# A change to a kernel

A Trainium2 kernel in Tile. Each change is traced through the code before it is run; then its result is given, and at the end why.

## The inputs

From the reference program:

~~~python
D_MODEL = 2048
BATCH = 1
SEQ = 256
DEPTH = 2
CHUNK = 64
N_EVEN = (DEPTH + 1) // 2
N_ODD = DEPTH // 2
NORM_EPS = 1e-6
RWKV_WIDTH = D_MODEL // 2
RWKV_HEAD = 64
RWKV_HEADS = RWKV_WIDTH // RWKV_HEAD
DECAY_LORA = max(32, int(round(1.8 * D_MODEL ** 0.5 / 32)) * 32)
AAA_LORA = max(32, int(round(1.8 * D_MODEL ** 0.5 / 32)) * 32)
GATE_LORA = max(32, int(round(0.6 * D_MODEL ** 0.8 / 32)) * 32)
RWKV_LN_EPS = 64e-5
RWKV_PROJ = 3 * RWKV_WIDTH + DECAY_LORA + AAA_LORA + GATE_LORA
SSM_WIDTH = D_MODEL // 2
SSM_HEAD = 64
SSM_HEADS = SSM_WIDTH // SSM_HEAD
SSM_STATE = 128
SSM_GROUPS = 2
SSM_CONV = 4
SSM_CONV_CH = SSM_WIDTH + 2 * SSM_GROUPS * SSM_STATE
SSM_PROJ = SSM_WIDTH + SSM_CONV_CH + SSM_HEADS
IN_AB = RWKV_PROJ + SSM_PROJ
MIX_AB = RWKV_WIDTH + SSM_WIDTH
ATT_HEADS = 16
ATT_HEAD = D_MODEL // ATT_HEADS
LEFT_CHUNKS = 8
BAND = (LEFT_CHUNKS + 1) * CHUNK
REL_PAST_CLIP = 256
REL_FUTURE = CHUNK - 1
REL_BUCKETS = REL_PAST_CLIP + REL_FUTURE + 1
~~~

The reference program's inputs, by name, type and shape:

~~~text
x: float32 [1, 256, 2048]
norm_g: float32 [2, 4, 2048]
w_in_ab: float32 [1, 2048, 6096]
rwkv_mu: float32 [1, 3520]
rwkv_w0: float32 [1, 1024]
rwkv_w2: float32 [1, 96, 1024]
rwkv_a0: float32 [1, 1024]
rwkv_a2: float32 [1, 96, 1024]
rwkv_g2: float32 [1, 256, 1024]
rwkv_k_k: float32 [1, 1024]
rwkv_k_a: float32 [1, 1024]
rwkv_r_k: float32 [1, 16, 64]
rwkv_ln_w: float32 [1, 1024]
rwkv_ln_b: float32 [1, 1024]
ssm_conv_w: float32 [1, 4, 1536]
ssm_conv_b: float32 [1, 1536]
ssm_dt_bias: float32 [1, 16]
ssm_A_log: float32 [1, 16]
ssm_D: float32 [1, 16]
ssm_norm_w: float32 [1, 1024]
w_out_ab: float32 [1, 2048, 2048]
w_qkv: float32 [1, 2048, 6144]
attn_rel_bias: float32 [1, 16, 320]
w_out_c: float32 [1, 2048, 2048]
ffn_w_gate: float32 [2, 2048, 5632]
ffn_w_up: float32 [2, 2048, 5632]
ffn_w_down: float32 [2, 5632, 2048]
~~~

## The kernel

This version passes the check below. Parts that the changes do not touch are left out, as marked.

~~~python
import math
from contextlib import ExitStack
import numpy as np
import concourse.bass as bass
import concourse.tile as tile
from concourse import mybir
from concourse._compat import with_exitstack
F32 = mybir.dt.float32
F32R = mybir.dt.float32r
AF = mybir.ActivationFunctionType
ALU = mybir.AluOpType
AX = mybir.AxisListType
PSUM = bass.MemoryType.PSUM
P = 128
T = 256
D = 2048
KT = D // P
DFF = 5632
NFF = DFF // 512
EPS = 1e-6
PRI_STREAM = 4000
PRI_NORM = 8000
PRI_EVAC = 9000
HEAD, TAIL = 8, 6
PRI_FIRST = 100000
LN_EPS = 64e-5
CW = math.exp(-0.5)
C_ID, C_BLK, C_AA, C_SCAN, C_TRI, C_GT = 0, 128, 256, 384, 640, 768
NCONST = 896
_PF = {}
# ... lines 31 to 37 left out
NPF = _n
N_MU = 28
R_DTB, R_ALOG, R_D, R_G = 0, 16, 32, 48
NROW = 48 + 4 * D
def _consts():
    c = np.zeros((P, NCONST), np.float32)
    i = np.arange(P)
    c[:, C_ID:C_ID + 128] = np.eye(P)
    c[:, C_BLK:C_BLK + 128] = (i[:, None] // 64) == (i[None, :] // 64)
    ii, tt = i[:, None] % 64, i[None, :] % 64
    c[:, C_AA:C_AA + 128] = np.where(i[None, :] < 64, ii < tt, ii <= tt)
    c[:, C_SCAN:C_SCAN + 256] = (np.arange(256) % 64 != 0)[None, :]
    c[:, C_TRI:C_TRI + 128] = i[:, None] <= i[None, :]
    c[:, C_GT:C_GT + 128] = i[:, None] > i[None, :]
    return c
def _units(w):
    k, n = w.shape
    return np.ascontiguousarray(w.reshape(k // 256, 2, P, n // 512, 512).transpose(3, 0, 2, 1, 4))
def _lay_out(x, norm_g, w_in_ab, rwkv_mu, rwkv_w0, rwkv_w2, rwkv_a0, rwkv_a2, rwkv_g2, rwkv_k_k,
             rwkv_k_a, rwkv_r_k, rwkv_ln_w, rwkv_ln_b, ssm_conv_w, ssm_conv_b, ssm_dt_bias, ssm_A_log,
             ssm_D, ssm_norm_w, w_out_ab, w_qkv, attn_rel_bias, w_out_c, ffn_w_gate, ffn_w_up,
             ffn_w_down):
    arr = {}
    arr["x"] = np.ascontiguousarray(x[0])
    w = w_in_ab[0]
    pieces = [w[:, 3072:3520], w[:, 6080:6096], np.zeros((D, 48), w.dtype)]
    for hf in range(2):
        for base in (1024, 0, 2048):
            pieces.append(w[:, base + 512 * hf:base + 512 * hf + 512])
    pieces += [w[:, 5568:6080], w[:, 4544:5568], w[:, 3520:4544]]
    arr["w_in"] = _units(np.concatenate(pieces, axis=1))
    arr["w_oab"] = _units(w_out_ab[0])
    q, k, v = (w_qkv[0][:, i * D:(i + 1) * D].reshape(D, 4, 512) for i in range(3))
    arr["w_qkv"] = _units(np.stack([q, k, v], axis=2).reshape(D, 3 * D))
    arr["w_oc"] = _units(w_out_c[0])
    for l in range(2):
        g = ffn_w_gate[l].reshape(D, NFF, 512)
        u = ffn_w_up[l].reshape(D, NFF, 512)
        arr[f"w_gu{l}"] = _units(np.stack([g, u], axis=2).reshape(D, 2 * DFF))
        arr[f"w_dn{l}"] = _units(ffn_w_down[l])
    pf = np.zeros((P, NPF), np.float32)
    def put(name, vec):
        vec = vec.reshape(-1, P).T
        pf[:, _PF[name]:_PF[name] + vec.shape[1]] = vec
    mu = rwkv_mu[0]
    pf[:96, _PF["mu_wc"]] = mu[3072:3168]
    pf[:96, _PF["mu_ac"]] = mu[3168:3264]
    put("mu_gc", mu[3264:3520])
    put("mu_r", mu[0:1024])
    put("mu_k", mu[1024:2048])
    put("mu_v", mu[2048:3072])
    put("w0", rwkv_w0[0])
    put("a0", rwkv_a0[0])
    put("k_k", rwkv_k_k[0])
    put("k_a", rwkv_k_a[0])
    put("r_k", rwkv_r_k[0].reshape(-1))
    put("ln_w", rwkv_ln_w[0])
    put("ln_b", rwkv_ln_b[0])
    put("norm_w", ssm_norm_w[0])
    order = np.r_[1024:1536, 0:1024]
    cw = ssm_conv_w[0][:, order]
    pf[:, _PF["conv_w"]:_PF["conv_w"] + 48] = cw.reshape(4, 12, P).transpose(2, 1, 0).reshape(P, 48)
    put("conv_b", ssm_conv_b[0][order])
    put("g00", norm_g[0, 0])
    put("g02", norm_g[0, 2])
    put("g10", norm_g[1, 0])
    put("g12", norm_g[1, 2])
    arr["pf"] = pf
    arr["rows"] = np.concatenate([ssm_dt_bias[0], ssm_A_log[0], ssm_D[0], norm_g[0, 1], norm_g[0, 3],
                                  norm_g[1, 1], norm_g[1, 3]])[None, :].astype(np.float32)
    arr["w2"] = np.ascontiguousarray(rwkv_w2[0])
    arr["a2"] = np.ascontiguousarray(rwkv_a2[0])
    arr["g2"] = np.ascontiguousarray(rwkv_g2[0].reshape(2, P, 2, 512).transpose(2, 1, 0, 3))
    qp = np.arange(P)[:, None]
    b = attn_rel_bias[0]
    bias = np.empty((16, P, 384), np.float32)
    for tau, (c0, nk) in enumerate(((0, 128), (128, 256))):
        qq = qp + 128 * tau
        kk = np.arange(nk)[None, :]
        rel = np.clip(qq - kk, -63, 256) + 63
        seen = kk < (qq // 64 + 1) * 64
        bias[:, :, c0:c0 + nk] = np.where(seen[None], b[:, rel], np.float32(-1e30))
    arr["bias"] = np.ascontiguousarray(bias.reshape(4, 4, P, 384).transpose(0, 2, 1, 3))
    arr["cst"] = _consts()
    return arr
@with_exitstack
def encoder_body(ctx: ExitStack, tc: tile.TileContext, A):
    nc = tc.nc
    act, dve, pool, pe = nc.scalar, nc.vector, nc.gpsimd, nc.tensor
    inv = dve
    cst = ctx.enter_context(tc.tile_pool(name="cst", bufs=1))
    wpool = ctx.enter_context(tc.tile_pool(name="wpool", bufs=5))
    ring = [wpool]
    turn = [0]
    S = ctx.enter_context(tc.tile_pool(name="S", bufs=12))
    sm = ctx.enter_context(tc.tile_pool(name="sm", bufs=2))
    pad_sm = sm.tile([P, 16], F32, tag="pad", name="pad_sm", bufs=1)
    pmm = ctx.enter_context(tc.tile_pool(name="pmm", bufs=4, space=PSUM))
    pra = ctx.enter_context(tc.tile_pool(name="pra", bufs=2, space=PSUM))
    psa = ctx.enter_context(tc.tile_pool(name="psa", bufs=2, space=PSUM))
    out_dst = A["out"].rearrange("(t p) (n j) -> p n t j", p=P, j=512)
    x_src = A["x"].rearrange("(t p) (n j) -> p n t j", p=P, j=512)
    def load_x(pool_, tag):
        tiles = []
        for n in range(4):
            t = pool_.tile([P, 2, 512], F32, tag=tag, name=f"x_{tag}_{n}")
            act.dma_start(t, x_src[:, n])
            tiles.append(t)
        return tiles
    warm = S.tile([P, 256], F32, tag="S", name="warm")
    pool.memset(warm, 0.5)
    cc = cst.tile([P, NCONST], F32, name="cc")
    pf = cst.tile([P, NPF], F32, name="pf")
    x_in = [S.tile([P, 2, 512], F32, tag="S", name=f"x_in_{n}") for n in range(4)]
    first = []
    evacs = []
    with tc.high_priority(offset=PRI_FIRST):
        nc.sync.dma_start(cc[:, 0:128], A["cst"][:, 0:128])
        nc.sync.dma_start(pf, A["pf"])
        last = None
        for kind, n in (("x", 0), ("w", 0), ("w", 1), ("x", 1), ("w", 2), ("w", 3), ("x", 2), ("x", 3)):
            with tc.issue_after(last.ins) if last is not None else ExitStack():
                if kind == "x":
                    last = nc.sync.dma_start(x_in[n], x_src[:, n])
                else:
                    raw = wpool.tile([P, 2, 512], F32, tag="raw", name=f"raw_first_{n}", bufs=4)
                    last = nc.sync.dma_start(raw, A["w_in"][0, n])
                    first.append(raw)
        act.dma_start(cc[:, 128:NCONST], A["cst"][:, 128:NCONST])
        ps = psa.tile([P, 512], F32, tag="sa", name="warm_ps")
        for i in range(4):
            pe.matmul(ps[:, 0:256], lhsT=warm[:, 0:128], rhs=warm, start=True, stop=True)
    ident = cc[:, C_ID:C_ID + 128]
    blk = cc[:, C_BLK:C_BLK + 128]
    mask_aa = cc[:, C_AA:C_AA + 128]
    scan_m = cc[:, C_SCAN:C_SCAN + 256]
    tri = cc[:, C_TRI:C_TRI + 128]
    gt = cc[:, C_GT:C_GT + 128]
    def col(name, i=0, rows=P):
        return pf[:rows, _PF[name] + i:_PF[name] + i + 1]
    rows = cst.tile([P, 48], F32, name="rows")
    act.dma_start(rows, A["rows"][0:1, 0:48].partition_broadcast(P))
    om = cst.tile([P, N_MU], F32, name="om")
    dve.tensor_scalar(om, pf[:, 0:N_MU], -1.0, 1.0, op0=ALU.mult, op1=ALU.add)
    hw0 = cst.tile([P, 16], F32, name="hw0")
    dve.tensor_scalar(hw0, pf[:, _PF["w0"]:_PF["w0"] + 16], 0.5, None, op0=ALU.mult)
    hka = cst.tile([P, 8], F32, name="hka")
    dve.tensor_scalar(hka, pf[:, _PF["k_a"]:_PF["k_a"] + 8], 0.5, None, op0=ALU.mult)
    oka = cst.tile([P, 8], F32, name="oka")
    dve.tensor_scalar(oka, hka, -1.0, 1.0, op0=ALU.mult, op1=ALU.add)
    ncw = cst.tile([P, 1], F32, name="ncw")
    pool.memset(ncw, -0.5 * CW)
    hcv = cst.tile([P, 60], F32, name="hcv")
    dve.tensor_scalar(hcv, pf[:, _PF["conv_w"]:_PF["conv_w"] + 60], 0.5, None, op0=ALU.mult)
    def stream(wname, n, nk):
        src = A[wname]
        for u in range(nk // 2):
            with tc.high_priority(offset=PRI_STREAM):
                if first:
                    raw = first.pop(0)
                else:
                    raw = wpool.tile([P, 2, 512], F32, tag="raw", name=f"raw_{wname}_{n}_{u}", bufs=4)
                    nc.sync.dma_start(raw, src[n, u])
                pair = []
                for h in range(2):
                    wp = ring[turn[0] % len(ring)]
                    turn[0] += 1
                    hi = wp.tile([P, 512], F32R, tag="hi", name=f"hi_{wname}_{n}_{u}_{h}")
                    lo = wp.tile([P, 512], F32R, tag="lo", name=f"lo_{wname}_{n}_{u}_{h}")
                    with tc.issue_after(evacs[u].ins) if wname == "w_in" and n == 0 else ExitStack():
                        act.copy(hi, raw[:, h, :])
                    dve.tensor_tensor(lo, raw[:, h, :], hi.bitcast(F32), op=ALU.subtract)
                    pair.append((hi, lo))
            yield from pair
    def mm_chunk(wname, n, st, width=512, head=0, tail=0):
        nk = 4 * len(st)
        ps = [pmm.tile([P, 512], F32, tag="mm", name=f"mm_{wname}_{n}_{t}") for t in range(2)]
        held = []
        for kt, (hi, lo) in enumerate(stream(wname, n, nk)):
            held.append((kt, hi, lo))
            if head - 1 <= kt < nk - tail or kt == nk - 1:
                for t in range(2):
                    for k_, h_, l_ in held:
                        sh, sl = st[k_ // 4]
                        xh = sh[:, k_ % 4, t * P:(t + 1) * P]
                        xl = sl[:, k_ % 4, t * P:(t + 1) * P]
                        o = ps[t][:, :width]
                        pe.matmul(o, lhsT=xh, rhs=h_[:, :width], start=k_ == 0, stop=False)
                        pe.matmul(o, lhsT=xh, rhs=l_[:, :width], start=False, stop=False)
                        pe.matmul(o, lhsT=xl, rhs=h_[:, :width], start=False, stop=k_ == nk - 1)
                held = []
        return ps
    def rsqrt_mean(ssum, n, eps, tag, shape):
        v = sm.tile(shape, F32, tag="rs_" + tag, name="rs_" + tag)
        dve.tensor_scalar(v, ssum, 1.0 / n, eps, op0=ALU.mult, op1=ALU.add)
        act.activation(v, v, AF.Sqrt)
        dve.reciprocal(v, v)
        return v
    def split_evac(ps, sh, sl, kts, g):
        for i, kt in enumerate(kts):
            gc = g(kt)
            last = act.activation(sh[:, kt % 4, :], ps[:, i, :], AF.Copy, scale=gc)
            dve.scalar_tensor_tensor(sl[:, kt % 4, :], ps[:, i, :], gc, sh[:, kt % 4, :].bitcast(F32),
                                     op0=ALU.mult, op1=ALU.subtract)
        return last
    def pre_norm(xt, gname, tag):
        st = [(S.tile([P, 4, T], F32R, tag="S", name=f"sh_{tag}_{n}"),
               S.tile([P, 4, T], F32R, tag="S", name=f"sl_{tag}_{n}")) for n in range(4)]
        evacs.clear()
        split = 0 if tag == "in" else 2
        for t in range(2):
            for n in range(split):
                sh, sl = st[n]
                with tc.high_priority(offset=PRI_EVAC):
                    ps = psa.tile([P, 4, P], F32, tag="sa", name=f"ph_{tag}_{n}_{t}")
                    for i in range(4):
                        pe.transpose(ps[:, i, :], xt[n][:, t, i * P:(i + 1) * P], ident)
                    for i in range(4):
                        gc = col(gname, 4 * n + i)
                        xh = sh[:, i, t * P:(t + 1) * P]
                        last = act.activation(xh, ps[:, i, :], AF.Copy, scale=gc)
                        dve.scalar_tensor_tensor(sl[:, i, t * P:(t + 1) * P], ps[:, i, :], gc, xh.bitcast(F32),
                                                 op0=ALU.mult, op1=ALU.subtract)
        for n in range(split, 4):
            sh, sl = st[n]
            with tc.high_priority(offset=PRI_NORM):
                for hh in range(2):
                    ps = psa.tile([P, 2, T], F32, tag="sa", name=f"pn_{tag}_{n}_{hh}")
                    for t in range(2):
                        for i in range(2):
                            c0 = (2 * hh + i) * P
                            pe.transpose(ps[:, i, t * P:(t + 1) * P], xt[n][:, t, c0:c0 + P], ident)
                    last = split_evac(ps, sh, sl, [4 * n + 2 * hh, 4 * n + 2 * hh + 1], lambda kt: col(gname, kt))
                    evacs.append(last)
        ssq = sm.tile([P, 2, 4], F32, tag="ssq", name=f"ssq_{tag}")
        for n in range(4):
            for t in range(2):
                junk = sm.tile([P, 512], mybir.dt.bfloat16, tag="junk", name=f"junk_{tag}_{n}_{t}", bufs=1)
                with tc.issue_after(last.ins):
                    act.activation(junk, xt[n][:, t, :], AF.Square, accum_out=ssq[:, t, n:n + 1])
        ssum = sm.tile([P, 2], F32, tag="ssum", name=f"ssum_{tag}")
        dve.tensor_reduce(ssum, ssq, axis=AX.X, op=ALU.add)
        return st, rsqrt_mean(ssum, D, EPS, "pre", [P, 2])
    def out_norm(wname, st, grow, xres, tag, last=False):
        ssq = sm.tile([P, 2, 4], F32, tag="ssq", name=f"ssq_{tag}")
        part = sm.tile([P, 2], F32, tag="part", name=f"part_{tag}")
        rs = sm.tile([P, 2], F32, tag="rs_post", name=f"rs_{tag}")
        mg = []
        for n in range(4):
            gb = sm.tile([P, 512], F32, tag="gb", name=f"gb_{tag}_{n}", bufs=1)
            r0 = R_G + grow * D + n * 512
            pool.dma_start(gb, A["rows"][0:1, r0:r0 + 512].partition_broadcast(P))
            ps = mm_chunk(wname, n, st, tail=TAIL if n == 3 else 0)
            m = S.tile([P, 2, 512], F32, tag="S", name=f"m_{tag}_{n}")
            mg.append(m)
            with tc.high_priority(offset=PRI_NORM):
                for t in range(2):
                    junk = sm.tile([P, 512], mybir.dt.bfloat16, tag="junk", name=f"junk_{tag}_{n}_{t}", bufs=1)
                    act.activation(junk, ps[t], AF.Square, accum_out=ssq[:, t, n:n + 1])
                    if n == 3:
                        act.activation(rs[:, t:t + 1], ssq[:, t, 3:4], AF.Sqrt, scale=1.0 / D, bias=part[:, t:t + 1])
                        dve.tensor_tensor(m[:, t, :], ps[t], gb, op=ALU.mult)
                        dve.reciprocal(rs[:, t:t + 1], rs[:, t:t + 1])
                        for j in range(4):
                            dve.scalar_tensor_tensor(mg[j][:, t, :], mg[j][:, t, :], rs[:, t:t + 1], xres[j][:, t, :],
                                                     op0=ALU.mult, op1=ALU.add)
                            if last:
                                nc.sync.dma_start(out_dst[:, j, t], mg[j][:, t, :])
                    else:
                        dve.tensor_tensor(m[:, t, :], ps[t], gb, op=ALU.mult)
                if n == 0:
                    d = sm.tile([P, 1], F32, tag="pre", name=f"pre_{tag}")
                    act.activation(d, ssq[:, 0, 0:1], AF.Sqrt)
                if n == 2:
                    dve.tensor_reduce(part, ssq[:, :, 0:3], axis=AX.X, op=ALU.add)
                    dve.tensor_scalar(part, part, 1.0 / D, EPS, op0=ALU.mult, op1=ALU.add)
        return mg
    def ffn(l, xt):
        st, rs = pre_norm(xt, f"g{l}2", f"f{l}")
        with ExitStack() as mx:
            hp = mx.enter_context(tc.tile_pool(name=f"ff{l}", bufs=2 * NFF, reuse_waits="tile"))
            hid = []
            for j in range(NFF):
                pg = mm_chunk(f"w_gu{l}", 2 * j, st, head=HEAD if j == 0 else 0)
                sg = hp.tile([P, 2, 512], F32, tag="sg", name=f"sg_{l}_{j}", bufs=2)
                for t in range(2):
# ... lines 324 to 328 left out
                sh = hp.tile([P, 4, T], F32R, tag="hid", name=f"hh_{l}_{j}")
                sl = hp.tile([P, 4, T], F32R, tag="hid", name=f"hl_{l}_{j}")
                for hh in range(2):
                    ps = psa.tile([P, 2, T], F32, tag="sa", name=f"ht_{l}_{j}_{hh}")
                    for i in range(2):
                        for t in range(2):
                            c0 = (2 * hh + i) * P
                            pe.transpose(ps[:, i, t * P:(t + 1) * P], sg[:, t, c0:c0 + P], ident)
                    act.copy(sh[:, 2 * hh:2 * hh + 2, :], ps)
                    dve.tensor_tensor(sl[:, 2 * hh:2 * hh + 2, :], ps, sh[:, 2 * hh:2 * hh + 2, :].bitcast(F32),
                                      op=ALU.subtract)
                hid.append((sh, sl))
            return out_norm(f"w_dn{l}", hid, 2 * l + 1, xt, f"fo{l}", last=l == 1)
    def mixer0(xt):
        st, rs = pre_norm(xt, "g00", "in")
        hrs = sm.tile([P, 2], F32, tag="hrs", name="hrs")
        dve.tensor_scalar(hrs, rs, 0.5, None, op0=ALU.mult)
        with ExitStack() as mx:
            R = mx.enter_context(tc.tile_pool(name="R", bufs=9, reuse_waits="tile"))
            R1 = mx.enter_context(tc.tile_pool(name="R1", bufs=1, reuse_waits="tile"))
            R2 = mx.enter_context(tc.tile_pool(name="R2", bufs=2, reuse_waits="tile"))
            M = mx.enter_context(tc.tile_pool(name="M", bufs=4, reuse_waits="tile"))
            def r4(name, dt=F32, shape=(P, 4, T)):
                return R.tile(list(shape), dt, tag="r4", name=name)
            def m4(name, shape):
                return M.tile(list(shape), F32, tag="m4", name=name)
            def proj(n, width=512):
                ps = mm_chunk("w_in", n, st, width)
                tm = R2.tile([P, 2, 512], F32, tag="tm", name=f"tm_{n}")
                for t in range(2):
                    act.activation(tm[:, t, :width], ps[t][:, :width], AF.Copy, scale=rs[:, t:t + 1])
                return tm
            def tr2(tm, c0s, width=P, name=""):
                ps = psa.tile([P, 2, T], F32, tag="sa", name=f"tr_{name}")
                for i, c0 in enumerate(c0s):
                    for t in range(2):
                        pe.transpose(ps[:width, i, t * P:(t + 1) * P], tm[:, t, c0:c0 + width], ident)
                return ps
            def shift_mix(ps, out, mi, n=P):
                act.activation(out, ps, AF.Copy, scale=om[:n, mi:mi + 1])
                dve.scalar_tensor_tensor(out[:, 1:T], ps[:, 0:T - 1], pf[:n, mi:mi + 1], out[:, 1:T],
                                         op0=ALU.mult, op1=ALU.add)
            tm0 = proj(0, 464)
            wa = R1.tile([96, 2, T], F32, tag="wa", name="wa")
# ... lines 373 to 376 left out
            sg = R1.tile([P, 2, T], F32, tag="sgc", name="sgc")
# ... lines 378 to 382 left out
            dt = R1.tile([P, 2, 16], F32, tag="dt", name="dt")
            adt = R1.tile([P, 2, 16], F32, tag="adt", name="adt")
            e1 = sm.tile([P, 2, 16], F32, tag="e1", name="e1")
            e2 = sm.tile([P, 2, 16], F32, tag="e2", name="e2")
            e3 = sm.tile([P, 2, 16], F32, tag="e3", name="e3")
            nA = sm.tile([P, 16], F32, tag="nA", name="nA")
            def rowbc(r0):
                return rows[:, None, r0:r0 + 16].broadcast_to([P, 2, 16])
# ... lines 391 to 406 left out
            def c64(ap):
                return ap.rearrange("p q (c t) -> p (q c) t", t=64)
            yst = []
            def rwkv_half(hf):
                f0 = 4 * hf
                w2 = R1.tile([96, 2, 512], F32, tag="wg", name=f"w2_{hf}")
# ... lines 413 to 416 left out
                bkv = R1.tile([P, 16, 192], F32, tag="bkv", name=f"bkv{hf}")
                for which in range(3):
                    tm = proj(1 + 3 * hf + which)
                    for q2 in range(2):
                        ps = tr2(tm, [256 * q2, 256 * q2 + 128], P, f"{which}{hf}{q2}")
                        for i in range(2):
# ... lines 423 to 425 left out
                            elif which == 1:
                                shift_mix(ps[:, i, :], r[:, q, :], _PF["mu_r"] + f0 + q)
                            else:
                                mi = _PF["mu_v"] + f0 + q
                                mu = pf[:, mi:mi + 1]
# ... lines 431 to 438 left out
                    if which == 0:
                        lw = r4(f"lw{hf}")
                        a = r4(f"a{hf}")
                        for wi, dst in ((0, lw), (1, a)):
                            for q2 in range(2):
                                ps = pra.tile([P, 2, T], F32, tag="ra", name=f"lo{hf}{wi}{q2}")
# ... lines 445 to 455 left out
                        for q in range(4):
                            dve.tensor_tensor_scan(c[:, q, :], scan_m, lw[:, q, :], 0.0, op0=ALU.mult, op1=ALU.add)
                        dve.tensor_tensor(lw, c, lw, op=ALU.subtract)
                        kk = r4(f"kk{hf}")
                        for q in range(4):
                            act.activation(kk[:, q, :], k[:, q, :], AF.Square, scale=col("k_k", f0 + q))
                        for q2 in range(2):
                            ps = pra.tile([P, 2, T], F32, tag="ra", name=f"ss{hf}{q2}")
# ... lines 464 to 471 left out
                        wt = R2.tile([P, 16], F32, tag="wt", name=f"wt{hf}")
# ... lines 473 to 487 left out
                    elif which == 1:
# ... lines 489 to 494 left out
                        AA = R1.tile([P, 32, 128], F32, tag="AA", name=f"AA{hf}")
                        for ch in range(4):
                            pss = [pra.tile([P, 4, 128], F32, tag="ra", name=f"aa{hf}{ch}{hp}") for hp in range(2)]
# ... lines 498 to 506 left out
                        NBS = r4(f"NB{hf}", shape=(P, 32, 32))
                        NB = NBS[0:64]
                        TG = r4(f"TG{hf}", shape=(64, 32, 32))
                        tmp = R1.tile([64, 256], F32, tag="itmp", name=f"itmp{hf}")
# ... lines 511 to 520 left out
                g2 = R1.tile([P, 2, 512], F32, tag="wg", name=f"g2_{hf}")
                pool.dma_start(g2, A["g2"][hf])
                bv = r4(f"bv{hf}")
                for q2 in range(2):
                    ps = pra.tile([P, 2, T], F32, tag="ra", name=f"bo{hf}{q2}")
# ... lines 526 to 530 left out
                for ch in range(4):
                    ps = pra.tile([P, 4, 128], F32, tag="ra", name=f"bt{hf}{ch}")
                    for q in range(4):
                        pe.transpose(ps[:, q, :], bkv[:, 4 * q + ch, 0:128], ident)
                    act.copy(bkt[ch // 2][:, ch % 2], ps)
                    ps = pra.tile([P, 512], F32, tag="ra", name=f"vt{hf}{ch}")
                    for q in range(4):
                        pe.transpose(ps[:, q * P:(q + 1) * P], bkv[:, 4 * q + ch, 64:192], ident)
                    act.copy(uv[ch // 2][64:128, ch % 2, :], ps[64:128])
                    pool.memset(uv[ch // 2][0:64, ch % 2, :], 0.0)
                Sf = R1.tile([64, 32, 64], F32, tag="bkv", name=f"Sf{hf}")
# ... lines 542 to 546 left out
                for b2 in range(2):
                    ps = pra.tile([P, 16, 32], F32, tag="ra", name=f"ga{hf}{b2}")
                    for b in range(16):
                        bb = 16 * b2 + b
                        pe.matmul(ps[32:64, b, :], lhsT=AA[0:32, bb, 32:64], rhs=TG[0:32, bb, :],
                                  start=True, stop=True)
                    act.copy(TG[32:64, 16 * b2:16 * b2 + 16, :], ps[32:64])
                for b2 in range(2):
                    ps = pra.tile([P, 16, 32], F32, tag="ra", name=f"gb{hf}{b2}")
                    for b in range(16):
                        bb = 16 * b2 + b
                        pe.matmul(ps[0:32, b, :], lhsT=TG[32:64, bb, :], rhs=Sf[32:64, bb, 32:64],
                                  start=True, stop=True)
                    act.copy(Sf[0:32, 16 * b2:16 * b2 + 16, 32:64], ps[0:32])
                S1 = NBS[64:128].rearrange("p a b -> p (a b)").rearrange("p (c q t) -> p c q t", q=4, t=64)
                act.copy(S1, Sf.rearrange("p (c h q) t -> p c h q t", h=2, q=4)[:, :, 1])
                y = r4(f"y{hf}", shape=(P, 2, 512))
                H = None
                Hs2 = []
                for ch in range(4):
                    UV = uv[ch // 2][:, ch % 2, :]
                    Hs2.append(H)
                    ps = pra.tile([P, 4, 64], F32, tag="ra", name=f"cx{hf}{ch}")
                    for q in range(4):
                        for hp in range(2):
                            s = slice(64 * hp, 64 * hp + 64)
                            o = q * P + 64 * hp
                            pe.matmul(ps[s, q, :], lhsT=AA[:, 8 * ch + 4 * hp + q, 0:64], rhs=UV[:, o:o + 64],
                                      start=q == 0, stop=H is None and q == 3)
                    for q in range(4):
                        for hp in range(2):
# ... lines 578 to 581 left out
                    X = R2.tile([P, 4, 64], F32, tag="X", name=f"X{hf}{ch}", bufs=1)
                    act.copy(X, ps)
                    ps = pra.tile([P, 4, 64], F32, tag="ra", name=f"cu{hf}{ch}")
                    for q in range(4):
                        for hp in range(2):
                            s = slice(64 * hp, 64 * hp + 64)
                            S_ = S1[:, ch, q, :] if hp else Sf[:, 8 * ch + q, :]
                            pe.matmul(ps[s, q, :], lhsT=S_, rhs=X[s, q, :], start=True, stop=True)
                    Uq = UV[0:64].rearrange("p (q h v) -> p q h v", h=2, v=64)
                    act.copy(Uq[:, :, 0], ps[0:64])
                    dve.tensor_copy(Uq[:, :, 1], ps[64:128])
                    if ch < 3:
                        ps = pra.tile([P, 4, 64], F32, tag="ra", name=f"ch{hf}{ch}")
# ... lines 595 to 600 left out
                        Hn = R2.tile([P, 4, 128], F32, tag="H", name=f"H{hf}{ch}")
# ... lines 602 to 604 left out
                        if H is not None:
                            src = R2.tile([P, 4, 64], F32, tag="Ht", name=f"Ht{hf}{ch}", bufs=1)
# ... lines 607 to 613 left out
                    if ch % 2:
                        ps = pra.tile([P, 512], F32, tag="ra", name=f"cy{hf}{ch}")
# ... lines 616 to 622 left out
                        for q in range(4):
                            for hp in range(2):
                                o = q * P + 64 * hp
                                for c2 in (ch - 1, ch):
                                    yo = 64 * (c2 % 2)
                                    pe.matmul(ps[yo:yo + 64, o:o + 64], lhsT=AA[:, 8 * c2 + 4 * hp + q, 64:128],
                                              rhs=uv[c2 // 2][:, c2 % 2, o:o + 64],
                                              start=Hs2[c2] is None and q + hp == 0, stop=q + hp == 4)
                        act.copy(y[:, ch // 2, :], ps)
                    if ch < 3:
                        H = Hn
                yv = y.rearrange("p t (h v) -> p (t h) v", v=64)
                mean = sm.tile([P, 16], F32, tag="mean", name=f"mean{hf}")
                dve.tensor_reduce(mean, yv, axis=AX.X, op=ALU.add)
                dve.tensor_scalar(mean, mean, 1.0 / 64, None, op0=ALU.mult)
                dve.tensor_tensor(yv, yv, mean[:, :, None].broadcast_to([P, 16, 64]), op=ALU.subtract)
                sq = r4(f"sq{hf}", shape=(P, 16, 64))
                act.activation(sq, yv, AF.Square)
                var = sm.tile([P, 16], F32, tag="var", name=f"var{hf}")
# ... lines 642 to 645 left out
                sh = S.tile([P, 4, T], F32R, tag="S", name=f"yah{hf}")
                sl = S.tile([P, 4, T], F32R, tag="S", name=f"yal{hf}")
                for q2 in range(2):
                    ps = pra.tile([P, 2, T], F32, tag="ra", name=f"yt{hf}{q2}")
# ... lines 650 to 659 left out
                    ps = pra.tile([P, 2, T], F32, tag="ra", name=f"g{hf}{q2}")
# ... lines 661 to 665 left out
                    dve.tensor_tensor(y2, ps, y2, op=ALU.mult)
                    act.copy(sh[:, 2 * q2:2 * q2 + 2, :], y2)
                    dve.tensor_tensor(sl[:, 2 * q2:2 * q2 + 2, :], y2, sh[:, 2 * q2:2 * q2 + 2, :].bitcast(F32),
                                      op=ALU.subtract)
                yst.append((sh, sl))
            for hf in range(2):
                rwkv_half(hf)
            def conv_silu(ps, i, ft, out):
                w = 4 * ft
                act.activation(out, ps[:, i, :], AF.Identity, scale=hcv[:, w + 3:w + 4], bias=hcv[:, 48 + ft:49 + ft])
                for j in range(1, 4):
                    dve.scalar_tensor_tensor(out[:, j:T], ps[:, i, 0:T - j], hcv[:, w + 3 - j:w + 4 - j], out[:, j:T],
                                             op0=ALU.mult, op1=ALU.add)
            def conv_chunk(n, ft0, dst):
                tm = proj(n)
                for q2 in range(2):
                    ps = tr2(tm, [256 * q2, 256 * q2 + 128], P, f"cv{n}{q2}")
                    for i in range(2):
                        conv_silu(ps, i, ft0 + 2 * q2 + i, dst[:, 2 * q2 + i, :])
                th = tm.rearrange("p t j -> p (t j)").rearrange("p (f t) -> p f t", t=T)
                act.activation(th, dst, AF.Tanh)
                dve.scalar_tensor_tensor(dst, th, 1.0, dst, op0=ALU.add, op1=ALU.mult)
            bc = M.tile([P, 4, T], F32, tag="bc", name="bc", bufs=1)
            conv_chunk(7, 0, bc)
            btm = M.tile([P, 2, 128], F32, tag="btm", name="btm", bufs=1)
            ps = psa.tile([P, 2, T], F32, tag="sa", name="btp")
# ... lines 692 to 694 left out
            dec = M.tile([P, 2, 16], F32, tag="dec", name="dec", bufs=1)
            ps = psa.tile([P, 2, 16], F32, tag="sa", name="decp")
# ... lines 697 to 699 left out
            SM = M.tile([P, 2, 2, 128], F32, tag="SM", name="SM", bufs=1)
            ps = psa.tile([P, 2, 2, 128], F32, tag="sa", name="scp")
# ... lines 702 to 707 left out
            def hb(ap):
                return ap.rearrange("p (h v) -> p h v", v=64)
            def hbc(ap):
                return ap[:, :, None].broadcast_to([P, 8, 64])
            ygs = []
            for g in range(2):
                xf = m4(f"xf{g}", (P, 4, T))
                conv_chunk(8 + g, 4 + 4 * g, xf)
                xs = m4(f"xs{g}", (P, 2, 512))
                for t in range(2):
                    ps = psa.tile([P, 512], F32, tag="sa", name=f"xt{g}{t}")
                    for q in range(4):
                        pe.transpose(ps[:, q * P:(q + 1) * P], xf[:, q, t * P:(t + 1) * P], ident)
                    act.copy(xs[:, t, :], ps)
                xc = m4(f"xc{g}", (P, 2, 512))
                yg = xs
                h8 = slice(8 * g, 8 * g + 8)
                Hs = None
                for t in range(2):
                    dve.tensor_tensor(hb(xc[:, t, :]), hb(xs[:, t, :]), hbc(dt[:, t, h8]), op=ALU.mult)
                    L = m4(f"L{g}{t}", (P, 8, 128))
                    pool.tensor_tensor(L, gt[:, None, :].broadcast_to([P, 8, 128]),
                                       adt[:, t, h8, None].broadcast_to([P, 8, 128]), op=ALU.mult)
                    for h4 in range(2):
                        ps = psa.tile([P, 4, 128], F32, tag="sa", name=f"sg{g}{t}{h4}")
                        for h in range(4):
                            pe.matmul(ps[:, h, :], lhsT=L[:, 4 * h4 + h, :], rhs=tri, start=True, stop=True)
                        act.activation(L[:, 4 * h4:4 * h4 + 4, :], ps, AF.Exp)
                    dve.tensor_tensor(L, L, SM[:, g, t, None, :].broadcast_to([P, 8, 128]), op=ALU.mult)
                    dve.tensor_tensor(hb(yg[:, t, :]), hb(xs[:, t, :]), hbc(rows[:, R_D + 8 * g:R_D + 8 * g + 8]),
                                      op=ALU.mult)
                    ps = psa.tile([P, 512], F32, tag="sa", name=f"yd{g}{t}")
                    for h in range(8):
                        pe.matmul(ps[:, 64 * h:64 * h + 64], lhsT=L[:, h, :], rhs=xc[:, t, 64 * h:64 * h + 64],
                                  start=True, stop=True)
                    dve.tensor_tensor(yg[:, t, :], yg[:, t, :], ps, op=ALU.add)
                    if t == 0:
                        xd = M.tile([P, 512], F32, tag="xd", name=f"xd{g}", bufs=1)
                        dve.tensor_tensor(hb(xd), hb(xc[:, 0, :]), hbc(dec[:, 0, h8]), op=ALU.mult)
                        ps = psa.tile([P, 512], F32, tag="sa", name=f"hs{g}")
                        pe.matmul(ps, lhsT=btm[:, g, :], rhs=xd, start=True, stop=True)
                        Hs = R2.tile([P, 512], F32, tag="H", name=f"Hs{g}")
                        act.copy(Hs, ps)
                    else:
                        ps = psa.tile([P, 512], F32, tag="sa", name=f"yo{g}")
                        pe.matmul(ps, lhsT=bc[:, 2 + g, P:T], rhs=Hs, start=True, stop=True)
                        yo = M.tile([P, 512], F32, tag="xd", name=f"yo{g}", bufs=1)
                        dve.tensor_tensor(hb(yo), hb(ps), hbc(dec[:, 1, h8]), op=ALU.mult)
                        dve.tensor_tensor(yg[:, t, :], yg[:, t, :], yo, op=ALU.add)
                ygs.append(yg)
            for g in range(2):
                yg = ygs[g]
                ps2 = mm_chunk("w_in", 10 + g, st)
                z = m4(f"z{g}", (P, 2, 512))
                zt = R2.tile([P, 2, 512], F32, tag="tm", name=f"zt{g}")
                sq = sm.tile([P, 2], F32, tag="gsq", name=f"gsq{g}")
                for t in range(2):
                    act.activation(z[:, t, :], ps2[t], AF.Copy, scale=rs[:, t:t + 1])
                    act.activation(zt[:, t, :], ps2[t], AF.Tanh, scale=hrs[:, t:t + 1])
                    dve.scalar_tensor_tensor(z[:, t, :], zt[:, t, :], 1.0, z[:, t, :], op0=ALU.add, op1=ALU.mult)
                    dve.scalar_tensor_tensor(yg[:, t, :], yg[:, t, :], 0.5, z[:, t, :], op0=ALU.mult, op1=ALU.mult)
                    act.activation(zt[:, t, :], yg[:, t, :], AF.Square, accum_out=sq[:, t:t + 1])
                rg = rsqrt_mean(sq, 512, EPS, "gr", [P, 2])
                for t in range(2):
                    dve.tensor_scalar(yg[:, t, :], yg[:, t, :], rg[:, t:t + 1], None, op0=ALU.mult)
                sh = S.tile([P, 4, T], F32R, tag="S", name=f"ybh{g}")
                sl = S.tile([P, 4, T], F32R, tag="S", name=f"ybl{g}")
                for q2 in range(2):
                    ps = psa.tile([P, 2, T], F32, tag="sa", name=f"yb{g}{q2}")
                    for i in range(2):
                        for t in range(2):
                            c0 = (2 * q2 + i) * P
                            pe.transpose(ps[:, i, t * P:(t + 1) * P], yg[:, t, c0:c0 + P], ident)
                    split_evac(ps, sh, sl, [2 * q2, 2 * q2 + 1], lambda kt: col("norm_w", 4 * g + kt))
                yst.append((sh, sl))
        wx = ctx.enter_context(tc.tile_pool(name="wx", bufs=4, reuse_waits="tile"))
        ring[:] = [wpool, wx, wpool, wx, wpool, wx, wpool, wx, wpool]
        with ExitStack() as mx:
            xres = load_x(mx.enter_context(tc.tile_pool(name="X0", bufs=4, reuse_waits="tile")), "x0")
            return out_norm("w_oab", yst, 0, xres, "o0")
    def mixer1(xt):
        st, rs = pre_norm(xt, "g10", "qkv")
        rq = sm.tile([P, 2], F32, tag="rq", name="rq")
        dve.tensor_scalar(rq, rs, P ** -0.5, None, op0=ALU.mult)
        with ExitStack() as mx:
            B = mx.enter_context(tc.tile_pool(name="B", bufs=2, reuse_waits="tile"))
            O = mx.enter_context(tc.tile_pool(name="O", bufs=8, reuse_waits="tile"))
            ost = []
            for g in range(4):
                bias = B.tile([P, 4, 384], F32, tag="bias", name=f"bias{g}")
                pool.dma_start(bias, A["bias"][g])
                fm = []
                for which in range(2):
                    ps2 = mm_chunk("w_qkv", 3 * g + which, st, head=HEAD if g + which == 0 else 0)
                    tm = B.tile([P, 2, 512], F32, tag="tm", name=f"qk{g}{which}")
                    sc = rq if which == 0 else rs
                    for t in range(2):
                        act.activation(tm[:, t, :], ps2[t], AF.Copy, scale=sc[:, t:t + 1])
                    f = B.tile([P, 4, T], F32, tag=f"fm{which}", name=f"fm{g}{which}")
                    for q2 in range(2):
                        ps = psa.tile([P, 2, T], F32, tag="sa", name=f"qt{g}{which}{q2}")
                        for i in range(2):
                            for t in range(2):
                                c0 = (2 * q2 + i) * P
                                pe.transpose(ps[:, i, t * P:(t + 1) * P], tm[:, t, c0:c0 + P], ident)
                        if q2 == 0:
                            act.copy(f[:, 0:2, :], ps)
                        else:
                            dve.tensor_copy(f[:, 2:4, :], ps)
                    fm.append(f)
                qf, kf = fm
                pts = []
                for h in range(4):
                    ps = pra.tile([P, 384], F32, tag="ra", name=f"sc{g}{h}")
                    pe.matmul(ps[:, 0:128], lhsT=qf[:, h, 0:P], rhs=kf[:, h, 0:P], start=True, stop=True)
                    pe.matmul(ps[:, 128:384], lhsT=qf[:, h, P:T], rhs=kf[:, h, :], start=True, stop=True)
                    s = B.tile([P, 384], F32, tag="s", name=f"s{g}{h}")
                    dve.tensor_tensor(s, ps, bias[:, h, :], op=ALU.add)
                    mxv = sm.tile([P, 4], F32, tag="mx", name=f"mx{g}{h}")
                    dve.tensor_reduce(mxv[:, 0:1], s[:, 0:128], axis=AX.X, op=ALU.max)
                    dve.tensor_reduce(mxv[:, 1:2], s[:, 128:384], axis=AX.X, op=ALU.max)
                    dve.tensor_scalar(mxv[:, 0:2], mxv[:, 0:2], -1.0, None, op0=ALU.mult)
                    for t, (c0, c1) in enumerate(((0, 128), (128, 384))):
                        act.activation(s[:, c0:c1], s[:, c0:c1], AF.Exp, bias=mxv[:, t:t + 1],
                                       accum_out=mxv[:, 2 + t:3 + t])
                    dve.reciprocal(mxv[:, 2:4], mxv[:, 2:4])
                    for t, (c0, c1) in enumerate(((0, 128), (128, 384))):
                        dve.tensor_scalar(s[:, c0:c1], s[:, c0:c1], mxv[:, 2 + t:3 + t], None, op0=ALU.mult)
                    ps = pra.tile([P, 384], F32, tag="ra", name=f"pt{g}{h}")
                    for i in range(3):
                        pe.transpose(ps[:, i * P:(i + 1) * P], s[:, i * P:(i + 1) * P], ident)
                    pt = B.tile([P, 384], F32, tag="pt", name=f"ptr{g}{h}", bufs=6)
                    act.copy(pt, ps)
                    pts.append(pt)
                ps2 = mm_chunk("w_qkv", 3 * g + 2, st)
                v = B.tile([P, 2, 512], F32, tag="v", name=f"v{g}")
                for t in range(2):
                    act.activation(v[:, t, :], ps2[t], AF.Copy, scale=rs[:, t:t + 1])
                sh = O.tile([P, 4, T], F32R, tag="o", name=f"oh{g}")
                sl = O.tile([P, 4, T], F32R, tag="o", name=f"ol{g}")
                for h in range(4):
                    ps = pra.tile([P, T], F32, tag="ra", name=f"ov{g}{h}")
                    v0 = v[:, 0, h * P:(h + 1) * P]
                    pe.matmul(ps[:, 0:P], lhsT=v0, rhs=pts[h][:, 0:P], start=True, stop=True)
                    pe.matmul(ps[:, P:T], lhsT=v0, rhs=pts[h][:, P:T], start=True, stop=False)
                    pe.matmul(ps[:, P:T], lhsT=v[:, 1, h * P:(h + 1) * P], rhs=pts[h][:, T:384], start=False, stop=True)
                    act.copy(sh[:, h, :], ps)
                    dve.tensor_tensor(sl[:, h, :], ps, sh[:, h, :].bitcast(F32), op=ALU.subtract)
                ost.append((sh, sl))
            return out_norm("w_oc", ost, 2, xt, "o1")
    x1 = mixer0(x_in)
# ... lines 859 to 861 left out
def kernel(**inputs):
    import concourse.bacc as _bacc
    from concourse.bass_utils import run_bass_kernel_spmd as _run
    arrays = _lay_out(**{k: np.asarray(v) for k, v in inputs.items()})
    nc = _bacc.Bacc("TRN2", target_bir_lowering=False, num_devices=1)
    aps = {k: nc.dram_tensor("in_" + k, a.shape, mybir.dt.from_np(a.dtype), kind="ExternalInput").ap()
           for k, a in arrays.items()}
    aps["out"] = nc.dram_tensor("out_0", (T, D), F32, kind="ExternalOutput").ap()
    with tile.TileContext(nc) as tc:
        encoder_body(tc, aps)
    r = _run(nc, [{"in_" + k: a for k, a in arrays.items()}], core_ids=[0])
    return r.results[0]["out_0"].reshape(1, T, D)
~~~

## The check

Each version is built for the chip and then run in the instruction-level simulator with its race detector on. The run must end, and the outputs must be finite and agree with the reference within bounds. A version can fail by a data race, a semaphore race, a deadlock, NaN or inf, wrong values, a read of memory that it has not written, or a refusal by the build. The simulator fills memory that was never written with NaN and refuses most reads of bytes that still belong to an earlier tile. Tile gives a tile its slot at its first write; tiles of one tag take their slots in the order in which the code first writes them, while other ready work may be reordered; a deadlock over slots is found when the kernel is built.

## Change 1, to the kernel above

~~~diff
--- before.py
+++ after.py
@@ -126,7 +126,7 @@
     act, dve, pool, pe = nc.scalar, nc.vector, nc.gpsimd, nc.tensor
     inv = dve
     cst = ctx.enter_context(tc.tile_pool(name="cst", bufs=1))
-    wpool = ctx.enter_context(tc.tile_pool(name="wpool", bufs=5))
+    wpool = ctx.enter_context(tc.tile_pool(name="wpool", bufs=3))
     ring = [wpool]
     turn = [0]
     S = ctx.enter_context(tc.tile_pool(name="S", bufs=12))
@@ -160,7 +160,7 @@
                 if kind == "x":
                     last = nc.sync.dma_start(x_in[n], x_src[:, n])
                 else:
-                    raw = wpool.tile([P, 2, 512], F32, tag="raw", name=f"raw_first_{n}", bufs=4)
+                    raw = wpool.tile([P, 2, 512], F32, tag="raw", name=f"raw_first_{n}")
                     last = nc.sync.dma_start(raw, A["w_in"][0, n])
                     first.append(raw)
         act.dma_start(cc[:, 128:NCONST], A["cst"][:, 128:NCONST])
@@ -196,19 +196,17 @@
                 if first:
                     raw = first.pop(0)
                 else:
-                    raw = wpool.tile([P, 2, 512], F32, tag="raw", name=f"raw_{wname}_{n}_{u}", bufs=4)
+                    raw = wpool.tile([P, 2, 512], F32, tag="raw", name=f"raw_{wname}_{n}_{u}")
                     nc.sync.dma_start(raw, src[n, u])
-                pair = []
-                for h in range(2):
-                    wp = ring[turn[0] % len(ring)]
-                    turn[0] += 1
-                    hi = wp.tile([P, 512], F32R, tag="hi", name=f"hi_{wname}_{n}_{u}_{h}")
-                    lo = wp.tile([P, 512], F32R, tag="lo", name=f"lo_{wname}_{n}_{u}_{h}")
-                    with tc.issue_after(evacs[u].ins) if wname == "w_in" and n == 0 else ExitStack():
-                        act.copy(hi, raw[:, h, :])
-                    dve.tensor_tensor(lo, raw[:, h, :], hi.bitcast(F32), op=ALU.subtract)
-                    pair.append((hi, lo))
-            yield from pair
+                wp = ring[turn[0] % len(ring)]
+                turn[0] += 1
+                hi = wp.tile([P, 2, 512], F32R, tag="hi", name=f"hi_{wname}_{n}_{u}")
+                lo = wp.tile([P, 2, 512], F32R, tag="lo", name=f"lo_{wname}_{n}_{u}")
+                with tc.issue_after(evacs[u].ins) if wname == "w_in" and n == 0 else ExitStack():
+                    act.copy(hi, raw)
+                dve.tensor_tensor(lo, raw, hi.bitcast(F32), op=ALU.subtract)
+            for h in range(2):
+                yield hi[:, h, :], lo[:, h, :]
     def mm_chunk(wname, n, st, width=512, head=0, tail=0):
         nk = 4 * len(st)
         ps = [pmm.tile([P, 512], F32, tag="mm", name=f"mm_{wname}_{n}_{t}") for t in range(2)]
@@ -780,8 +778,8 @@
                             pe.transpose(ps[:, i, t * P:(t + 1) * P], yg[:, t, c0:c0 + P], ident)
                     split_evac(ps, sh, sl, [2 * q2, 2 * q2 + 1], lambda kt: col("norm_w", 4 * g + kt))
                 yst.append((sh, sl))
-        wx = ctx.enter_context(tc.tile_pool(name="wx", bufs=4, reuse_waits="tile"))
-        ring[:] = [wpool, wx, wpool, wx, wpool, wx, wpool, wx, wpool]
+        wx = ctx.enter_context(tc.tile_pool(name="wx", bufs=2, reuse_waits="tile"))
+        ring[:] = [wpool, wx, wpool, wx, wpool]
         with ExitStack() as mx:
             xres = load_x(mx.enter_context(tc.tile_pool(name="X0", bufs=4, reuse_waits="tile")), "x0")
             return out_norm("w_oab", yst, 0, xres, "o0")
~~~

### Trace

1. The hunks, in order.
 - `wpool` default `bufs` goes from 5 to 3, which touches SBUF tags `raw`, `hi`, `lo`.
 - `raw_first_{n}` loses `bufs=4`, so tag `raw` now has 3 slots. This touches the prologue's sync-queue loads of `A["w_in"][0, 0..3]`.
 - `stream`: `raw` is 3 slots here too. `hi` and `lo` become `[P, 2, 512]`, one pair per unit of two k-tiles. There is one `act.copy` and one subtract per unit, `turn` steps once per unit, and slices `hi[:, h, :]`, `lo[:, h, :]` are yielded.
 - `wx` goes from 4 to 2 slots, and `ring` becomes a period of 5 (`wpool, wx, wpool, wx, wpool`).

2. Space. `wpool` before: `raw` 4 × 4096 = 16384, `hi` and `lo` 5 × 2048 each = 20480, together 36864 bytes per partition. After: `raw` 3 × 4096 = 12288, `hi` and `lo` 3 × 4096 each = 24576, together 36864. `wx` before: 2 × 4 × 2048 = 16384; after: 2 × 2 × 4096 = 16384. Both sums are unchanged, so no space refusal comes from here.

3. Operands. `act.copy(hi, raw)` moves 1024 elements per partition, SBUF to SBUF, F32 to F32R, with equal shapes. The Trainium skill's page "ScalarE: Activation LUTs" gives a free size limit of 64K for SBUF. `dve.tensor_tensor(lo, raw, hi.bitcast(F32), ...)` has three `[P, 2, 512]` operands, all starting at partition 0. The matmul takes `h_[:, :width]` with `h_ = hi[:, h, :]`, a contiguous `[P, 512]` slice. For width 464 it is `[P, 464]`, matching `ps[t][:, :width]`. Each half is written by the unit's copy or subtract before the yield. Nothing here is illegal or unwritten.

4. Does the generator still give k-tiles in order? For u = 0 it yields h = 0 and 1, which are kt 0 and 1; u = 3 gives kt 6 and 7; u = 7 gives kt 14 and 15. The names `hi`, `lo` are rebound only after both yields, and `held` keeps the slices. The values are those of the earlier split.

5. Can the held windows fit the ring? With `head=8` the matmuls begin at kt = 7, so units 0 to 3 are live: four units. Any four consecutive places of the cyclic ring of 5 use at most three of `wpool` (3 slots) and two of `wx` (2 slots). With `tail=6` and nk = 16, kt 10 to 15 are held, that is units 5, 6, 7; with nk = 44, kt 38 to 43, units 19, 20, 21. Three units fit. In `mixer0` the ring is `wpool` alone, but its `w_in` chunks use head = tail = 0, so each k-tile is consumed at once. The `hi`/`lo` rings raise no slot cycle.

6. The prologue has four `raw` tiles and now three slots. The loop order is x0, w0, w1, x1, w2, w3, x2, x3, all by `nc.sync.dma_start`, each inside `tc.issue_after(last.ins)`. By hand: w0 takes `raw` slot 0, w1 slot 1, w2 slot 2. The tile `raw_first_3` has no free slot at its first write and needs `raw_first_0` released. Formerly the fourth slot served it at once. The question is whether `raw_first_0` can be released before x2 and x3, which stand behind w3 on the sync queue by the `issue_after` edges.

7. What releases `raw_first_0`? Its readers are unit 0 of `stream("w_in", 0, 16)`: `act.copy(hi, raw)` and the subtract, which also reads `hi`. The copy is inside `with tc.issue_after(evacs[u].ins) if wname == "w_in" and n == 0`, so for u = 0 it is behind `evacs[0]` on the ScalarE queue. `pre_norm(xt, "g00", "in")` has `split = 0`, so `evacs[0]` is the last activation of `split_evac` at n = 0, hh = 0.

8. What does `evacs[0]` need? Its data are the transposes of `xt[0][:, t, c0:c0 + P]`, from x0 only, plus `ident` and `pf`, which are loaded ahead of everything. On data alone, x0 would suffice and w3 would merely come late, with x2 following. This looks like an escape, but the output remains to be checked.

9. The output of `evacs[0]` is `sh[:, kt % 4, :]` with kt = 1, in `sh_in_0`, made by `S.tile([P, 4, T], F32R, tag="S", ...)`. The input tiles are also `S.tile([P, 2, 512], F32, tag="S", name=f"x_in_{n}")`. Tiles of one tag are first written in code order. For tag `S` that order is `warm` (memset), `x_in_0`, `x_in_1`, `x_in_2`, `x_in_3`, then `sh_in_0`, whose first write is kt = 0 in the same `split_evac`, then `sl_in_0`. So `sh_in_0` may not get its slot before `x_in_2` and `x_in_3` have had their first writes, even though `S` has 12 slots and room is not short.

10. Following the chain round:
 - the load of `raw_first_3` needs the release of `raw_first_0`;
 - that release needs `act.copy(hi, raw)` of unit 0;
 - that copy is placed after `evacs[0]`;
 - `evacs[0]` writes `sh_in_0`, whose first write follows those of `x_in_2` and `x_in_3`;
 - the loads of `x_in_2` and `x_in_3` are placed after the load of `raw_first_3`.

 The chain closes on itself. Priorities do not break it: `PRI_FIRST`, `PRI_NORM` and `PRI_STREAM` choose among ready work only, and no member of this loop can become ready.

11. Could another release free a `raw` slot? `raw_first_1` and `raw_first_2` are read by units 1 and 2, whose copies are behind `evacs[1]` and `evacs[2]`. `evacs[1]` (n = 0, hh = 1) writes the same `sh_in_0`, and `evacs[2]` writes `sh_in_1`, later still in tag `S`. Both come after the blocked first write. No slot comes free another way.

12. Was the loop absent before? With four `raw` slots all four `raw_first` loads had a slot, so x2 and x3 went out, then `sh_in_0` was written. The first reuse was `raw_w_in_0_4` in `stream`, with no x load of the prologue behind it. The cycle is made by removing `bufs=4` with a default of 3.

13. Remaining place: the steady state of `raw` with 3 slots. Each later `raw` is read by one copy and one subtract after its load and no x load stands behind it by an edge, so it would be only a smaller prefetch. The left-out lines of `ffn` use the same `stream` and do not enter the loop.

14. Weighing: space, shapes, values and the ring counts close. The prologue cycle is independent of schedule, since each link is a slot, a tag order or an explicit edge, and it is met in the first loads. Slot deadlocks are found when the kernel is built. The forecast is a deadlock at build, on the slot for `raw_first_3`.

Verdict before the run: it deadlocks (chance of passing: 4 in 100).

### Result

The version deadlocked.

~~~text
DeadlockException: Deadlock detected!
Tile g2_0_1123 (needed by I-1124, InstDMACopy from kernel.py::520) is waiting for a slot of tag 'wg' of pool 'R1' (bufs=1); all of that tag's slots are held by w2_0_427.
Tile H02_1411 (needed by I-1412, InstMemset from kernel.py::601) is waiting for a slot of tag 'H' of pool 'R2' (bufs=2); all of that tag's slots are held by H00_1298, H01_1342.
Tile gb_o0_1_3874 (needed by I-3875, InstDMACopy from kernel.py::287) is waiting for a slot of tag 'gb' of pool 'sm' (bufs=1); all of that tag's slots are held by gb_o0_0_3717.
Tile raw_first_3_95 (needed by I-96, InstDMACopy from kernel.py::164) is waiting for a slot of tag 'raw' of pool 'wpool' (bufs=3); all of that tag's slots are held by raw_first_0_88, raw_first_1_90, raw_first_2_93.
Tile pn_in_1_0_145 (needed by I-146, InstMatmult from kernel.py::267) is waiting for a slot of tag 'sa' of pool 'psa' (bufs=2); all of that tag's slots are held by pn_in_0_0_127, pn_in_0_1_136.
If the tiles on a line above must be live at the same time, raise bufs= for their tag or give some of them another tag.
  line 868, in kernel: with tile.TileContext(nc) as tc:
~~~

## Trying a fix

Step 10 found this fault: `raw_first_3` waits at line 164 while `raw_first_0`, `raw_first_1` and `raw_first_2` hold the three `raw` slots. The repair must put loads `x_in_2` and `x_in_3` ahead of `w3`; reordering keeps three slots and adds no space.

~~~diff
--- before.py
+++ after.py
@@ -156,5 +156,5 @@
         nc.sync.dma_start(pf, A["pf"])
         last = None
-        for kind, n in (("x", 0), ("w", 0), ("w", 1), ("x", 1), ("w", 2), ("w", 3), ("x", 2), ("x", 3)):
+        for kind, n in (("x", 0), ("w", 0), ("w", 1), ("x", 1), ("w", 2), ("x", 2), ("x", 3), ("w", 3)):
             with tc.issue_after(last.ins) if last is not None else ExitStack():
                 if kind == "x":
~~~

All four x loads now precede the blocked load, so `sh_in_0` can be written, `evacs[0]` runs, and unit 0's copy and subtract release `raw_first_0`. The list `first` still holds units 0 to 3 in order, and the space total is unchanged. The remaining risk is a fault in the three-slot `hi` and `lo` rings that the build never reached; the four-unit head window fits the mixed ring by count, so a pass is likely. Chance of passing: 88 in 100.

The patched version passed the check.

The run confirms that ordering the loads of `x_in_2` and `x_in_3` ahead of `w3` removes the deadlock, and that the three-slot `raw`, `hi` and `lo` rings pass; the patched version was not run on a chip. The patch cures the fault and keeps all of the change. It gives up loading `raw_first_3` ahead of `x_in_2` and `x_in_3`. The order is not the only place to mend, although the try says that the repair must move these loads. Another is the `issue_after` edge by which the loads of `x_in_2` and `x_in_3` are placed after the load of `raw_first_3`.

## Why change 1 failed

The rule that decides the case comes from the check: tiles of one tag are first written in the order in which the code writes them. So a load that waits for a slot must not stand, by an `issue_after` edge, ahead of a first write that the release it waits for needs. Before change 1, `bufs=4` gave the fourth weight load a slot at once, so its place ahead of the last two x loads did no harm.

On a chip. The build stops while the instructions are being ordered, so no program exists and nothing reaches a chip.

The trace in hindsight. The forecast was right. Step 9 decided it, by setting `sh_in_0` behind `x_in_2` and `x_in_3` in tag `S` although slots are free; step 10 closed the circle. The message confirms the wait in step 6. That step slips only in putting each load inside `tc.issue_after(last.ins)`: at the first, x0, `last` is `None` and there is no edge, and the circle does not pass through that load. It names no `S` tile, but the unreleased `pn_in_0_0` and `pn_in_0_1` fit steps 9 and 10, and the patched version, which changes only the order of the loads, bears them out. It keeps the three slots and the wide `hi` and `lo`, which settles the doubts about space, operands and ring in steps 2, 3 and 5 for the simulator.

To carry over. When a change cuts the slots of a tag whose loads are chained with `issue_after`, count the loads in the chain against the slots. If one must wait, follow the release it waits for through the data, through the explicit edges and through the first-write order of every tag on the way, even a tag with free slots.
